# A change to a kernel

A Trainium2 kernel in raw Bass. Each change is traced through the code before it is run; then its result is given, and at the end why.

## The inputs

From the reference program:

~~~python
D_MODEL = 1024
BATCH = 1
SEQ = 256
DEPTH = 2
N_MIXERS = 4
HEAD_DIM = 64
N_HEADS = D_MODEL // HEAD_DIM
ROPE_THETA = 10000.0
RMS_EPS = 1e-6
NEG_INF = -1e30
ATTN_QBLOCK = 128
MOBA_BLOCK = 256
MOBA_TOPK = 3
MOBA_QCHUNK = 32
MLA_HEADS = N_HEADS
MLA_Q_LORA = 3 * D_MODEL // 8
MLA_KV_LORA = D_MODEL // 4
MLA_NOPE = HEAD_DIM
MLA_ROPE = HEAD_DIM // 2
MLA_V = HEAD_DIM
DIL_GROUPS = ((128, 1), (512, 4), (2048, 16))
DIL_HEADS = N_HEADS
DIL_BLOCK = 128
SB_HEADS = N_HEADS
SB_QBLOCK = 128
D_FF = ((8 * D_MODEL // 3 + 255) // 256) * 256
CONV_WIDTH = 3
CHUNK = 64
N_MIXERS_2 = 2
POOL_WINDOWS = (2, 4, 8, 16)
POOL_GROUPS = len(POOL_WINDOWS)
POOL_GW = D_MODEL // POOL_GROUPS
N_HEADS_2 = 16
HEAD_DIM_2 = D_MODEL // N_HEADS_2
LEFT_CHUNKS = 8
BAND_CHUNKS = LEFT_CHUNKS + 1
BAND = BAND_CHUNKS * CHUNK
REL_CLIP = 256
D_FF_2 = 2816
CONV_W = 3
N_A = (DEPTH + 1) // 2
N_B = DEPTH // 2
EPS = 1e-6
_drawn_inputs = setup_inputs
def setup_inputs(seed=0):
    out = dict(first_inputs(seed))
    for name, value in second_inputs(seed + 1).items():
        if name != "x":
            out[name + "_2"] = value
    return out
def setup_inputs(seed=0):
    import zlib
    import numpy as np
    out = dict(_drawn_inputs(seed))
    spreads = {}
    factors = {'norm_mix': 4.531,
     'b_q_norm': 8.0,
     'b_kv_norm': 8.0,
     'ffn_conv_b': 3.134,
     'mix_norm_2': 3.622,
     'ffn_norm_2': 3.356,
     'pool_b_2': 2.757,
     'attn_q_norm_2': 8.0,
     'attn_k_norm_2': 8.0,
     'attn_rel_bias_2': 5.712,
     'ffn_conv_b_2': 4.837}
    for name, (base, spread) in spreads.items():
        noise = np.random.default_rng([zlib.crc32(name.encode()), seed]).standard_normal(out[name].shape)
        drawn = base * np.exp(spread * noise) if base else spread * noise
        out[name] = jnp.asarray(drawn.astype(out[name].dtype))
    for name, factor in factors.items():
        out[name] = (out[name] * factor).astype(out[name].dtype)
    return out
~~~

## The kernel

This version passes the check below. Parts that the changes do not touch are left out, as marked.

~~~python
from contextlib import ExitStack
import numpy as np
import concourse.bass as bass
from concourse import mybir
F32 = mybir.dt.float32
F32R = mybir.dt.float32r
I32 = mybir.dt.int32
ALU = mybir.AluOpType
ACT = mybir.ActivationFunctionType
AX_X = mybir.AxisListType.X
S, D, KD = 256, 1024, 8
NF = 22
NG = 4
UNIT = 2048
RAW, RING = 3, 5
LOOK = 2
EPS = 1e-6
MAGIC = 1597463007.0
VECS = [("norm_mix", 16), ("norm_ffn", 16), ("norm_final", 8), ("mix_norm_2", 16), ("ffn_norm_2", 16),
        ("pool_b", 8), ("pool_scale", 8), ("b_q_norm", 3), ("b_kv_norm", 2), ("q_norm", 1), ("k_norm", 1),
        ("conv_w", 4 * 3 * NF), ("conv_b", 4 * NF)]
VEC_AT, VEC_N = {}, 0
for _name, _n in VECS:
    VEC_AT[_name] = VEC_N
    VEC_N += _n
CONSTS = [("ident", 128), ("cos0", 128), ("sin0", 128), ("cos1", 64), ("sin1", 64), ("mask0", 384),
          ("mask3", 384), ("icnt", 64)]
CON_AT, CON_N = {}, 0
for _name, _n in CONSTS:
    CON_AT[_name] = CON_N
    CON_N += _n
def unit_plan():
    plan = []
    def qkv(name):
        unit = lambda part, g: plan.append((name, part * 4 + g, KD, 256))
        unit(1, 0)
        unit(0, 0)
        for g in range(4):
            if g < 3:
                unit(1, g + 1)
                unit(0, g + 1)
            unit(2, g)
    def out(name):
        for m in range(4):
            plan.append((name, m, KD, 256))
    def ffn(layer):
        for i in range(11):
            plan.append((f"gate{layer}", i, KD, 256))
            plan.append((f"up{layer}", i, KD, 256))
        for m in range(4):
            for c, nk in enumerate((8, 8, 6)):
                plan.append((f"down{layer}_{c}", m, nk, 256))
# ... lines 53 to 69 left out
class Engine:
    def __init__(self, name, sem):
        self.name, self.sem, self.n, self.queue, self.seen = name, sem, 0, [], {}
    def wait(self, *tokens):
        for t in tokens:
            if t is None:
                continue
            sem, value = t
            if self.seen.get(id(sem), 0) < value:
                self.seen[id(sem)] = value
                self.queue.append(lambda e, sem=sem, value=value: e.wait_ge(sem, value))
    def do(self, fn, *tokens):
        self.wait(*tokens)
        self.n += 1
        self.queue.append(lambda e: fn(e).then_inc(self.sem, 1))
        return (self.sem, self.n)
    def quiet(self, fn, *tokens):
        self.wait(*tokens)
        self.queue.append(fn)
    def now(self):
        return (self.sem, self.n)
    def play(self, e):
        for fn in self.queue:
            fn(e)
def build(nc, dram, out):
    plan = unit_plan()
    with ExitStack() as ctx:
        def sb(name, shape, dt=F32, stack=ctx):
            return stack.enter_context(nc.sbuf_tensor(name, shape, dt))
        def sem(name):
            return ctx.enter_context(nc.semaphore(name))
        PE = Engine("pe", sem("s_pe"))
        AC = Engine("act", sem("s_act"))
        DV = Engine("dve", sem("s_dve"))
        PO = Engine("pool", sem("s_pool"))
        SP = Engine("sp", sem("s_sp"))
        s_raw = [sem(f"s_raw{i}") for i in range(RAW)]
        s_con, s_x, s_vec, s_out, s_x2 = (sem(f"s_{x}") for x in ("con", "x", "vec", "out", "x2"))
        s_bias = [sem("s_bias0"), sem("s_bias1")]
        raw = [sb(f"raw{i}", [128, UNIT]) for i in range(RAW)]
        whi = [sb(f"whi{i}", [128, UNIT], F32R) for i in range(RING)]
        wlo = [sb(f"wlo{i}", [128, UNIT], F32R) for i in range(RING)]
        xT = sb("xT", [128, KD, S])
        xh = sb("xh", [128, KD, S], F32R)
        xl = sb("xl", [128, KD, S], F32R)
        con = sb("con", [128, CON_N])
        vec = sb("vec", [128, VEC_N])
        ones = sb("ones", [128, 128])
        sq = sb("sq", [128, 2, S])
        ssum = sb("ssum", [128, 2, S])
        rb = sb("rb", [128, S])
        small = sb("small", [128, 16, 16])
        dg = sb("dg", [128, 2, 128])
        crs = sb("crs", [128, 2, 2, 64])
        rtmp = sb("rtmp", [128, 2, 256])
        ffn_mem = ExitStack()
        hh = sb("hh", [128, NF, S], F32R, ffn_mem)
        hl = sb("hl", [128, NF, S], F32R, ffn_mem)
        gp = [sb(f"gp{i}", [128, 2, S + 2], F32, ffn_mem) for i in range(2)]
        ssum2 = sb("ssum2", [128, 2, S], F32, ffn_mem)
        sq2 = sb("sq2", [128, 2, S], F32, ffn_mem)
        cts = [sb(f"ct{i}", [128, 2, S], F32, ffn_mem) for i in range(2)]
        ubs = [sb(f"ub{i}", [128, 2, S], F32, ffn_mem) for i in range(2)]
        hb = sb("hb", [128, 2, S], F32, ffn_mem)
        ffn_mem.close()
        att_mem = ExitStack()
        oh = sb("oh", [128, KD, S], F32R, att_mem)
        ol = sb("ol", [128, KD, S], F32R, att_mem)
        vv = sb("vv", [128, 2, D], F32, att_mem)
        n1 = sb("n1", [128, 2, 384], F32, att_mem)
        n2 = sb("n2", [128, 2, 384], F32, att_mem)
        scs = [sb(f"sc{i}", [128, 2, 384], F32, att_mem) for i in range(3)]
        pt = sb("pt", [128, 2, 384], F32, att_mem)
        two = ExitStack()
# ... lines 144 to 148 left out
        mla = ExitStack()
        qM = [sb(f"qM{i}", [96, 4, S], F32, mla) for i in range(2)]
        kM = [sb(f"kM{i}", [96, 4, S], F32, mla) for i in range(2)]
        cc = sb("cc", [128, 2, 672], F32, mla)
        kr = sb("kr", [128, 2, 32], F32, mla)
        ch, cl = oh[:, 3:8, :], ol[:, 3:8, :]
        mla.close()
        att_mem.close()
        pool_mem = ExitStack()
        ph = sb("ph", [128, KD, S + 16], F32, pool_mem)
        rb2 = sb("rb2", [128, S], F32, pool_mem)
        fix = [sb(f"fix{i}", [128, 2, 16], F32, pool_mem) for i in range(4)]
        pa = [sb(f"pa{i}", [128, 2, S + 16], F32, pool_mem) for i in range(5)]
        pool_mem.close()
        bank = [ctx.enter_context(nc.psum_tensor(f"bank{i}", [128, 512], F32)) for i in range(4)]
        SB = ctx.enter_context(nc.psum_tensor("SB", [128, 2, 512], F32))
        TB = ctx.enter_context(nc.psum_tensor("TB", [128, 2, 512], F32))
        def cst(name):
            n = dict(CONSTS)[name]
            return con[:, CON_AT[name]:CON_AT[name] + n]
        def vcol(name, i):
            return vec[:, VEC_AT[name] + i:VEC_AT[name] + i + 1]
        ident = cst("ident")
        t_x, t_x2, t_vec, t_con = (s_x, 16), (s_x2, 16), (s_vec, 16), (s_con, 16)
        SP.quiet(lambda e: e.dma_start(vec[:, :], dram["vec"]).then_inc(s_vec, 16))
        SP.quiet(lambda e: e.dma_start(xT[:, 0:4, :], dram["x"][:, 0:4, :]).then_inc(s_x, 16))
        t_ones = DV.do(lambda e: e.memset(ones[:, :], 1.0))
        hi_t, lo_t, used = {}, {}, {}
        stream = {"dma": 0, "hi": 0, "lo": 0}
        def load_unit():
            n = stream["dma"]
            if n >= len(plan):
                return
            name, i, nk, w = plan[n]
            SP.wait(lo_t.get(n - RAW))
            SP.quiet(lambda e: e.dma_start(raw[n % RAW][:, 0:nk * w], dram[name][i]).then_inc(s_raw[n % RAW], 16))
            stream["dma"] += 1
        def raw_here(n):
            return (s_raw[n % RAW], 16 * (n // RAW + 1))
        def split_hi():
            n = stream["hi"]
            if n >= len(plan) or (n >= RING and n - RING not in used):
                return False
            _, _, nk, w = plan[n]
            hi_t[n] = AC.do(lambda e: e.activation(whi[n % RING][:, 0:nk * w], raw[n % RAW][:, 0:nk * w], ACT.Copy),
                            raw_here(n), used.get(n - RING))
            stream["hi"] += 1
            return True
# ... lines 197 to 217 left out
        def catch_up():
            if stream["hi"] < lazy["n"] + LOOK + 2:
                split_hi()
            if stream["lo"] < min(stream["hi"], lazy["n"] + LOOK + 1):
                split_lo()
        def ready(n):
            while stream["lo"] <= n:
                if stream["hi"] <= stream["lo"]:
                    assert split_hi()
                split_lo()
        def unit(n):
            _, _, nk, w = plan[n]
            r = n % RING
            return (whi[r][:, 0:nk * w].rearrange("p (k n) -> p k n", k=nk),
                    wlo[r][:, 0:nk * w].rearrange("p (k n) -> p k n", k=nk))
        at = {"unit": 0}
        def next_unit():
            at["unit"] += 1
            return at["unit"] - 1
        free = [[] for _ in range(4)]
        turn = {"n": 0}
        held = set()
        def take():
            while True:
                b = turn["n"] % 4
                turn["n"] += 1
                if b not in held:
                    return b
        def hold():
            b = take()
            held.add(b)
            return b
        def three(po, ah, al, bh, bl, start, stop, tokens=(), done=False):
            PE.quiet(lambda e: e.matmul(po, ah, bh, start=start, stop=False, skip_group_check=True), *tokens)
            PE.quiet(lambda e: e.matmul(po, ah, bl, start=False, stop=False, skip_group_check=True))
            last = lambda e: e.matmul(po, al, bh, start=False, stop=stop, skip_group_check=True)
            if done:
                return PE.do(last)
            PE.quiet(last)
        def tensorT(n, b, k0, k1, ch_t, act_h, act_l, first, last, kk=0, mt=2):
            wh, wl = unit(n)
            po = bank[b][:, :].rearrange("p (m s) -> p m s", m=2)
            tok = None
            for k in range(k0, k1):
                for m in range(mt):
                    end = last and k == k1 - 1
                    waits = [hi_t[n], lo_t[n], *ch_t(k + kk)] + (free[b] if first and k == k0 and m == 0 else [])
                    tok = three(po[:, m, :], wh[:, k, m * 128:(m + 1) * 128], wl[:, k, m * 128:(m + 1) * 128],
                                act_h[:, k + kk, :], act_l[:, k + kk, :],
                                start=(first and k == k0 and m == 0), stop=end,
                                tokens=waits, done=(k == k1 - 1 and m == mt - 1))
            return tok
        x_t = [None] * KD
        xs_t = [[None, None] for _ in range(KD)]
        def split_x(k, gain, gi):
            g = vcol(gain, gi)
            a = AC.do(lambda e: e.activation(xh[:, k, :], xT[:, k, :], ACT.Copy, scale=g), x_t[k], t_vec, PE.now())
            d = DV.do(lambda e: e.scalar_tensor_tensor(out=xl[:, k, :], in0=xT[:, k, :], scalar=g,
                                                       in1=xh[:, k, :].bitcast(F32), op0=ALU.mult,
                                                       op1=ALU.subtract), a)
            xs_t[k] = [a, d]
        ss_t = {"t": None}
        sq_free = {"t": None}
        def squares(c):
            if c == 0:
                ss_t["t"] = AC.do(lambda e: e.activation(ssum[:, :, :], xT[:, 0:2, :], ACT.Square),
                                  x_t[0], x_t[1], PE.now())
                return
            a = AC.do(lambda e: e.activation(sq[:, :, :], xT[:, 2 * c:2 * c + 2, :], ACT.Square),
                      x_t[2 * c], x_t[2 * c + 1], sq_free["t"])
            ss_t["t"] = sq_free["t"] = DV.do(
                lambda e: e.tensor_tensor(ssum[:, :, :], ssum[:, :, :], sq[:, :, :], ALU.add), a, ss_t["t"])
        ss2 = {"t": None, "sq": None}
        def scaled_squares(c):
            dst = ssum2 if c == 0 else sq2
            for m in range(2):
                a = AC.do(lambda e, m=m: e.activation(dst[:, m, :], xT[:, 2 * c + m, :], ACT.Square,
                                                      scale=vcol("norm_final", 2 * c + m)), x_t[2 * c + m],
                          ss2["sq"], t_vec)
            ss2["t"] = a if c == 0 else DV.do(lambda e: e.tensor_tensor(ssum2[:, :, :], ssum2[:, :, :], sq2[:, :, :],
                                                                        ALU.add), a, ss2["t"])
            ss2["sq"] = ss2["t"] if c else None
        def rsqrt(v, y, t, tok):
            tok = DV.do(lambda e: e.tensor_scalar(t.bitcast(I32), v.bitcast(I32), 1, None,
                                                  ALU.logical_shift_right), tok)
            tok = DV.do(lambda e: e.tensor_scalar(y.bitcast(I32), t.bitcast(I32), -1.0, MAGIC, ALU.mult,
                                                  ALU.add), tok)
            for _ in range(3):
                tok = DV.do(lambda e: e.scalar_tensor_tensor(out=t, in0=y, scalar=-0.5, in1=v, op0=ALU.mult,
                                                             op1=ALU.mult), tok)
                tok = DV.do(lambda e: e.tensor_tensor(t, t, y, ALU.mult), tok)
                tok = DV.do(lambda e: e.scalar_tensor_tensor(out=y, in0=t, scalar=1.5, in1=y, op0=ALU.add,
                                                             op1=ALU.mult), tok)
            return tok
        s_free, tb_free = {"t": []}, {"t": []}
        rcol, rv, rt = small[:, 0, 0:2], small[:, 1, 0:2], small[:, 2, 0:2]
        r_t = {"col": None, "row": None}
        def token_sums(src, dst, tok):
            for h in range(2):
                for c in range(2):
                    fn = lambda e, h=h, c=c: e.matmul(dst[:, h:h + 1], src[:, c, h * 128:(h + 1) * 128],
                                                      ones[:, 0:1], start=(h == 0 and c == 0), stop=(c == 1),
                                                      skip_group_check=True)
                    if h == 1 and c == 1:
                        return PE.do(fn)
                    PE.quiet(fn, tok, t_ones, *s_free["t"])
        def rms_col():
            m = token_sums(ssum, SB[:, 0, :], ss_t["t"])
            v = DV.do(lambda e: e.tensor_scalar(rv, SB[:, 0, 0:2], 1.0 / D, EPS, ALU.mult, ALU.add), m, AC.now(),
                      PE.now())
            s_free["t"] = [v]
            r_t["col"] = rsqrt(rv, rcol, rt, v)
        def rms_row(col=None, row=None, q=0):
            col = rcol if col is None else col
            row = rb if row is None else row
            for h in range(2):
                t = DV.do(lambda e, h=h: e.tensor_scalar(dg[:, h, :], ident, col[:, h:h + 1], None, ALU.mult),
                          r_t["col"], t_con, PE.now())
            PE.quiet(lambda e: e.matmul(TB[:, q, 0:128], ones[:, :], dg[:, 0, :], start=True, stop=True,
                                        skip_group_check=True), t, *tb_free["t"])
            m = PE.do(lambda e: e.matmul(TB[:, q, 128:256], ones[:, :], dg[:, 1, :], start=True, stop=True,
                                         skip_group_check=True))
            r_t["row"] = DV.do(lambda e: e.tensor_copy(row[:, :], TB[:, q, 0:256]), m)
            tb_free["t"] = [r_t["row"]]
        def residual(b, c, tok, gain=None, gi=0, sums=True):
            r = DV.do(lambda e: e.tensor_tensor(xT[:, 2 * c:2 * c + 2, :].rearrange("p k s -> p (k s)"),
                                                bank[b][:, :], xT[:, 2 * c:2 * c + 2, :].rearrange("p k s -> p (k s)"),
                                                ALU.add), tok, *xs_t[2 * c], *xs_t[2 * c + 1], AC.now())
            free[b] = [r]
            x_t[2 * c] = x_t[2 * c + 1] = r
            if sums:
                squares(c)
            if sums == 2:
                scaled_squares(c)
            if gain:
                for k in (2 * c, 2 * c + 1):
                    split_x(k, gain, gi + k)
        def ffn(layer, func, next_gain, next_gi, sums=True):
            cw = lambda tap, f: vcol("conv_w", (layer * 3 + tap) * NF + f)
            cb = lambda f: vcol("conv_b", layer * NF + f)
            late = []
            xw = lambda k: xs_t[k]
            for i in range(2):
                pads = DV.do(lambda e, i=i: e.memset(gp[i][:, :, 0:2], 0.0), PE.now(), AC.now())
            conv = [None, None]
            hs_t = [[None, None] for _ in range(NF)]
            def evacuate(i, bg, bu, tg, tu, top):
                g, ct, ub = gp[i % 2], cts[i % 2], ubs[i % 2]
                rbb = rb[:, :].unsqueeze(1).to_broadcast([128, 2, S])
                pg = bank[bg][:, :].rearrange("p (m s) -> p m s", m=2)
                pu = bank[bu][:, :].rearrange("p (m s) -> p m s", m=2)
                d0 = DV.do(lambda e: e.tensor_tensor(g[:, :, 2:S + 2], pg, rbb, ALU.mult), tg, r_t["row"], pads,
                           conv_read.get(i - 2))
                free[bg] = [d0]
# ... lines 372 to 404 left out
                    def high():
                        tk["a"] = AC.do(lambda e: e.activation(hh[:, 2 * i:2 * i + 2, :], hb[:, :, :], ACT.Copy), d3)
                    def low():
                        d4 = DV.do(lambda e: e.tensor_tensor(hl[:, 2 * i:2 * i + 2, :], hb[:, :, :],
                                                             hh[:, 2 * i:2 * i + 2, :].bitcast(F32), ALU.subtract),
                                   tk["a"])
                        hs_t[2 * i] = hs_t[2 * i + 1] = [tk["a"], d4]
# ... lines 412 to 446 left out
        def natural(n, banks, act_h, act_l, act_t, halves=None):
# ... lines 448 to 450 left out
            for h in (range(2) if halves is None else halves):
# ... lines 452 to 454 left out
                for k in range(nk):
                    waits = [hi_t[n], lo_t[n], *act_t(k)] + (free[b] if k == 0 and new else [])
                    sl = slice(h * 128, (h + 1) * 128)
                    tok = three(po, act_h[:, k, sl], act_l[:, k, sl], wh[:, k, :], wl[:, k, :],
                                start=(k == 0), stop=(k == nk - 1), tokens=waits, done=(k == nk - 1))
                toks.append(tok)
            return toks
        def stat(i, j):
            return small[:, 3 + i, 4 * (j % 3):4 * (j % 3) + 4]
# ... lines 464 to 467 left out
        v_t = {}
        def scores(j, heads, scale, mask, m_t):
            sc, mxs, nms, lsum = scs[j % 3], stat(0, j), stat(1, j), stat(2, j)
            for a, (q, k, toks) in enumerate(heads):
# ... lines 472 to 487 left out
        def normalize(j):
            sc, lsum, linv = scs[j % 3], stat(2, j), stat(3, j)
            d = DV.do(lambda e: e.reciprocal(linv, lsum), p_t[j])
            for a in range(2):
                for h, sl in ((0, slice(0, 128)), (1, slice(128, 384))):
                    x = DV.do(lambda e, a=a, h=h, sl=sl: e.tensor_scalar(
                        sc[:, a, sl], sc[:, a, sl], linv[:, 2 * h + a:2 * h + a + 1], None, ALU.mult), d)
            p_t[j] = x
# ... lines 496 to 506 left out
        def values(j):
# ... lines 508 to 524 left out
            o_t[j] = [a_, d_]
        def project_out(gain, gi, sums=True):
            n0, n1_ = next_unit(), next_unit()
            bb = [None, None]
            st = {}
            ow = lambda k: o_t[k]
            def piece(ks):
                def run():
                    for k in ks:
                        if k == 0:
                            ahead(n0)
                            ahead(n1_)
                            st["b"] = (hold(), hold())
                        b0, b1 = st["b"]
                        st["t0"] = tensorT(n0, b0, k, k + 1, ow, oh, ol, k == 0, k == KD - 1)
                        st["t1"] = tensorT(n1_, b1, k, k + 1, ow, oh, ol, k == 0, k == KD - 1)
                return run
# ... lines 542 to 553 left out
            return (lambda ks: piece(ks)()), finish
        def heads_mixer(kind, gain, gi):
            last = {}
            rc = {}
            def begin():
                rms_col()
                if kind == 0:
                    for h in range(2):
                        for nm, c in (("cos0", 0), ("sin0", 1)):
                            rc["t"] = DV.do(lambda e, h=h, nm=nm, c=c: e.tensor_scalar(
                                crs[:, c, h, :], cst(nm)[:, h * 64:(h + 1) * 64], rcol[:, h:h + 1], None, ALU.mult),
                                r_t["col"], t_con)
            def group(g):
# ... lines 567 to 652 left out
                def bias():
                    if kind == 3:
                        load = (s_bias[0], 16 * (g + 1))
                        SP.wait(bw_free["t"], bm_t.get(g - 1))
                        SP.quiet(lambda e: e.dma_start(bw[0][:, :, :], dram["bias"][g]).then_inc(s_bias[0], 16))
                        m3 = cst("mask3")
                        p0 = PO.do(lambda e: e.tensor_tensor(
# ... lines 660 to 670 left out
            def pair_heads(j):
                g, c = j // 2, j % 2
                tk = [tt_t[g, 0], tt_t[g, 1]]
                return [(qT[g % 2][64 * a:64 * a + 64, c, :], kT[g % 2][64 * a:64 * a + 64, c, :], tk)
                        for a in range(2)]
            def mask_of(j):
                if kind == 0:
                    return cst("mask0").unsqueeze(1).to_broadcast([128, 2, 384]), [t_con]
                g, c = j // 2, j % 2
                return bm[g % 2][:, 2 * c:2 * c + 2, :], [bm_t[g]]
# ... lines 681 to 684 left out
            def slots_of(g):
                v = groups[g][0]
                if g == 3:
                    return [[v(2, 0)], [v(2, 1)], []]
                half, turn_over = groups[g + 1] = group(g + 1)
                return [[half(1, 0)], [half(1, 1)], [half(0, 0)], [half(0, 1), turn_over(1)], [v(2, 0)],
                        [turn_over(0), v(2, 1)]]
            sc_free[0] = sc_free[1] = sc_free[2] = [PE.now()]
            weave(slots_of, pair_heads, 0.125, mask_of, gain, gi, sc_read)
        def weave(slots_of, pair_heads, scale, mask_of, gain, gi, sc_read):
            def run(pieces):
                for p in pieces:
                    p()
# ... lines 698 to 732 left out
            finish()
        def latent_mixer(gain, gi):
            tcol = small[:, 12, 0:4]
            c_t = {}
# ... lines 737 to 850 left out
            def pair_heads(j):
                g, c = j // 2, j % 2
                tk = [tt_t[g, 0, c], tt_t[g, 1, c]]
                return [(qM[g % 2][:, 2 * c + a, :], kM[g % 2][:, 2 * c + a, :], tk) for a in range(2)]
            mask_of = lambda j: (cst("mask0").unsqueeze(1).to_broadcast([128, 2, 384]), [t_con])
            for p in sum(group(0), []):
                p()
            slots_of = lambda g: group(g + 1) if g < 3 else [[], [], []]
            weave(slots_of, pair_heads, 96 ** -0.5, mask_of, gain, gi, {})
        cs_t = {}
        def latent_chunks(tok, chunks):
            for c in chunks:
                b = take()
                for h in range(2):
                    m = PE.do(lambda e, h=h, c=c, b=b: e.transpose(bank[b][:, h * 128:(h + 1) * 128],
                                                                   cc[:, h, c * 128:(c + 1) * 128], ident),
                              tok, t_con, *free[b])
                g = vcol("b_q_norm", c) if c < 3 else vcol("b_kv_norm", c - 3)
                a = AC.do(lambda e, c=c, b=b, g=g: e.activation(ch[:, c, :], bank[b][:, 0:256], ACT.Copy, scale=g), m)
                d = DV.do(lambda e, c=c, b=b, g=g: e.scalar_tensor_tensor(
                    out=cl[:, c, :], in0=bank[b][:, 0:256], scalar=g, in1=ch[:, c, :].bitcast(F32), op0=ALU.mult,
                    op1=ALU.subtract), a)
                free[b] = [a, d]
                cs_t[c] = [a, d]
        def pool_mixer(next_gain, next_gi):
            n = next_unit()
            ready(n)
            t1 = token_sums(ssum, SB[:, 0, :], ss_t["t"])
            t2 = token_sums(ssum2, SB[:, 1, :], ss2["t"])
            z = PO.do(lambda e: e.memset(ph[:, :, 0:16], 0.0), PE.now(), AC.now(), DV.now())
            for i in range(5):
                z = PO.do(lambda e, i=i: e.memset(pa[i][:, :, 0:16], 0.0))
            gg, r2, rr = small[:, 4, 0:8], small[:, 5, 0:2], small[:, 6, 0:2]
            v = lambda name: vec[:, VEC_AT[name]:VEC_AT[name] + 8]
            t_gg = DV.do(lambda e: e.tensor_tensor(gg, v("norm_final"), v("mix_norm_2"), ALU.mult), t_vec, PE.now(),
                         AC.now())
            bs = small[:, 3, 0:8]
            t_bs = DV.do(lambda e: e.tensor_tensor(bs, v("pool_b"), v("pool_scale"), ALU.mult))
            t = DV.do(lambda e: e.tensor_scalar(rv, SB[:, 0, 0:2], 1.0 / D, EPS, ALU.mult, ALU.add), t1)
            t = rsqrt(rv, rcol, rt, t)
            t = DV.do(lambda e: e.tensor_tensor(rv, rcol, rcol, ALU.mult), t)
            t = DV.do(lambda e: e.tensor_tensor(rv, rv, SB[:, 1, 0:2], ALU.mult), t, t2)
            t = DV.do(lambda e: e.tensor_scalar(rv, rv, 1.0 / D, EPS, ALU.mult, ALU.add), t)
            s_free["t"] = [t]
            t = rsqrt(rv, r2, rt, t)
            r_t["col"] = DV.do(lambda e: e.tensor_tensor(rr, rcol, r2, ALU.mult), t)
            rms_row(rr, rb2, 0)
            t_both = r_t["row"]
            rms_row(rcol, rb, 1)
            order = (3, 1, 0, 2)
            h_t, y_t, xn_t = {}, {}, {}
            icnt = cst("icnt").rearrange("p (g s) -> p g s", g=4)
            bufs_of = {1: pa[0:2], 0: pa[2:3], 3: pa[3:5], 2: pa[3:5]}
            def normed(g):
                for k in (2 * g, 2 * g + 1):
                    h_t[g] = DV.do(lambda e, k=k: e.scalar_tensor_tensor(
                        out=ph[:, k, 16:S + 16], in0=xT[:, k, :], scalar=gg[:, k:k + 1], in1=rb2[:, :],
                        op0=ALU.mult, op1=ALU.mult), x_t[k], t_both, t_gg, PE.now())
            def windows(g):
                E = PO if g < 2 else DV
                h = ph[:, 2 * g:2 * g + 2, :]
                src, bufs = h, bufs_of[g]
                tok = h_t[g]
                for lvl in range(g + 1):
                    sh = 1 << lvl
                    dst = bufs[lvl % 2]
                    tok = E.do(lambda e, src=src, dst=dst, sh=sh: e.tensor_tensor(
                        dst[:, :, 16:S + 16], src[:, :, 16:S + 16], src[:, :, 16 - sh:S + 16 - sh], ALU.add),
                        tok, z, E.now())
                    src = dst
                return src, tok
            def differences(g, src, tok):
                h, f, w = ph[:, 2 * g:2 * g + 2, :], fix[g], 2 << g
                t0 = DV.do(lambda e: e.tensor_tensor(f[:, :, :], src[:, :, 16:32],
                                                    icnt[:, g, :].unsqueeze(1).to_broadcast([128, 2, 16]), ALU.mult),
                          tok, t_con)
                t0 = DV.do(lambda e: e.tensor_tensor(f[:, :, :], f[:, :, :], h[:, :, 16:32], ALU.subtract), t0)
                t1 = DV.do(lambda e: e.scalar_tensor_tensor(
                    out=h[:, :, 16:S + 16], in0=src[:, :, 16:S + 16], scalar=1.0 / w, in1=h[:, :, 16:S + 16],
                    op0=ALU.mult, op1=ALU.subtract), t0)
                y_t[g] = DV.do(lambda e: e.tensor_copy(h[:, :, 16:32], f[:, :, :]), t1)
            normed(1)
            normed(0)
            normed(3)
            w1, w0, w3 = windows(1), windows(0), windows(3)
            differences(3, *w3)
            differences(1, *w1)
            normed(2)
            differences(0, *w0)
            differences(2, *windows(2))
            wh, wl = unit(n)
            for g in order:
                a = AC.do(lambda e, g=g: e.activation(xh[:, 2 * g:2 * g + 2, :], ph[:, 2 * g:2 * g + 2, 16:S + 16],
                                                      ACT.Copy), y_t[g], PE.now())
                d = DV.do(lambda e, g=g: e.tensor_tensor(xl[:, 2 * g:2 * g + 2, :], ph[:, 2 * g:2 * g + 2, 16:S + 16],
                                                         xh[:, 2 * g:2 * g + 2, :].bitcast(F32), ALU.subtract), a)
                for k in (2 * g, 2 * g + 1):
                    xs_t[k] = [a, d]
            ready(n + 2)
            for k in range(KD):
                x_t[k] = DV.do(lambda e, k=k: e.scalar_tensor_tensor(
                    out=xT[:, k, :], in0=xT[:, k, :], scalar=vcol("norm_final", k), in1=rb[:, :], op0=ALU.mult,
                    op1=ALU.mult), r_t["row"], x_t[k], AC.now())
                x_t[k] = DV.do(lambda e, k=k: e.tensor_scalar(xT[:, k, :], xT[:, k, :], bs[:, k:k + 1], None,
                                                              ALU.add), t_bs, x_t[k])
            done_t = []
            for g in order:
                b = take()
                for k in (0, 1):
                    for m in range(2):
                        t = three(bank[b][:, m * 256:(m + 1) * 256], wh[:, 2 * g + k, m * 128:(m + 1) * 128],
                                  wl[:, 2 * g + k, m * 128:(m + 1) * 128], xh[:, 2 * g + k, :], xl[:, 2 * g + k, :],
                                  start=(k == 0 and m == 0), stop=(k == 1),
                                  tokens=[hi_t[n], lo_t[n], *xs_t[2 * g + k], *free[b]], done=(k == 1 and m == 1))
                done_t.append((g, b, t))
            used[n] = t
            for g, b, t in done_t:
                for m in range(2):
                    k = 2 * g + m
                    d = DV.do(lambda e, k=k, m=m, b=b: e.scalar_tensor_tensor(
                        out=xT[:, k, :], in0=bank[b][:, m * 256:(m + 1) * 256], scalar=vcol("pool_scale", k),
                        in1=xT[:, k, :], op0=ALU.mult, op1=ALU.add), t, x_t[k])
                    x_t[k] = d
                free[b] = [d]
            for c in range(4):
                squares(c)
                for k in (2 * c, 2 * c + 1):
                    split_x(k, next_gain, next_gi + k)
        load_unit()
        SP.quiet(lambda e: e.dma_start(xT[:, 4:8, :], dram["x"][:, 4:8, :]).then_inc(s_x2, 16))
        load_unit()
        load_unit()
        SP.quiet(lambda e: e.dma_start(con[:, :], dram["con"]).then_inc(s_con, 16))
        for k in range(KD):
            x_t[k] = t_x if k < 4 else t_x2
        for k in range(4):
            split_x(k, "norm_mix", k)
        ready(0)
        for k in range(4, KD):
            split_x(k, "norm_mix", k)
        ready(1)
        for c in range(4):
            squares(c)
        heads_mixer(0, "norm_ffn", 0)
        ffn(0, ACT.Gelu, "norm_mix", 8)
        latent_mixer("norm_ffn", 8)
        ffn(1, ACT.Gelu, None, 0, sums=2)
        pool_mixer("ffn_norm_2", 0)
        ffn(2, ACT.Silu, "mix_norm_2", 8)
        heads_mixer(3, "ffn_norm_2", 8)
        ffn(3, ACT.Silu, None, 0)
        SP.wait(*x_t)
        SP.quiet(lambda e: e.dma_start(out, xT[:, :, :]).then_inc(s_out, 16))
        SP.quiet(lambda e: e.wait_ge(s_out, 16))
        block = ctx.enter_context(nc.Block())
        @block.sync
        def _(e):
            SP.play(e)
        @block.scalar
        def _(e):
            AC.play(e)
        @block.vector
        def _(e):
            DV.play(e)
        @block.gpsimd
        def _(e):
            PO.play(e)
        @block.tensor
        def _(e):
            PE.play(e)
def lay_units(w, cols, nk=None):
    k, n = w.shape
    v = w.reshape(k // 128, 128, n // cols, cols)
    return np.ascontiguousarray(v.transpose(2, 1, 0, 3)).reshape(n // cols, 128, k // 128 * cols)
def chan(v):
    return np.ascontiguousarray(v.reshape(-1, 128).T)
def constants():
    def rope(dim):
        inv = np.float32(10000.0) ** (-np.arange(0, dim, 2, dtype=np.float32) / np.float32(dim))
        ang = np.arange(S, dtype=np.float32)[:, None] * inv[None, :].astype(np.float32)
        c, s = np.cos(ang).astype(np.float32), np.sin(ang).astype(np.float32)
        lay = lambda a: a.reshape(2, 128, dim).transpose(1, 0, 2).reshape(128, 2 * dim)
        return lay(np.concatenate([c, c], 1)), lay(np.concatenate([-s, s], 1))
    p = np.arange(128)[:, None]
    c0, s0 = rope(64)
    c1, s1 = rope(32)
    k0, k1 = np.arange(128)[None, :], np.arange(256)[None, :]
    big = np.float32(-1e30)
    mask0 = np.concatenate([np.where(k0 <= p, 0, big), np.where(k1 <= p + 128, 0, big)], 1)
    mask3 = np.concatenate([np.where(k0 // 64 <= p // 64, 0, big),
                            np.where(k1 // 64 <= (p + 128) // 64, 0, big)], 1)
    icnt = np.concatenate([1.0 / np.minimum(np.arange(16) + 1, w) for w in (2, 4, 8, 16)])[None].repeat(128, 0)
    return np.ascontiguousarray(np.concatenate([np.eye(128), c0, s0, c1, s1, mask0, mask3, icnt], 1),
                                dtype=np.float32)
def kernel(**inputs):
    import concourse.bacc as _bacc
    from concourse.bass_utils import run_bass_kernel_spmd as _run
    i = {k: np.asarray(v) for k, v in inputs.items()}
    a = {}
    a["x"] = i["x"][0].T.reshape(KD, 128, S).transpose(1, 0, 2)
    a["con"] = constants()
    a["vec"] = np.concatenate([
        chan(i["norm_mix"]), chan(i["norm_ffn"]), chan(i["norm_final"]), chan(i["mix_norm_2"]),
        chan(i["ffn_norm_2"]), chan(i["pool_b_2"]), chan(i["pool_scale_2"]), chan(i["b_q_norm"]),
        chan(i["b_kv_norm"]), chan(np.concatenate([i["attn_q_norm_2"], i["attn_q_norm_2"]], 1)),
        chan(np.concatenate([i["attn_k_norm_2"], i["attn_k_norm_2"]], 1)),
        chan(i["ffn_conv_w"]), chan(i["ffn_conv_w_2"]), chan(i["ffn_conv_b"]), chan(i["ffn_conv_b_2"])], 1)
    a["a_qkv"] = lay_units(i["a_w_qkv"][0], 256)
    a["a_o"] = lay_units(i["a_w_o"][0], 256)
    a["b_in"] = lay_units(i["b_w_in"][0][:, 0:512], 256)
    a["b_in2"] = lay_units(i["b_w_in"][0][:, 512:672], 160)
    a["b_uq"] = lay_units(i["b_w_uq"][0], 384)
    a["b_ukv"] = lay_units(i["b_w_ukv"][0], 512)
    a["b_o"] = lay_units(i["b_w_o"][0], 256)
    a["pool"] = i["pool_w_2"][0].reshape(8, 128, 256).transpose(1, 0, 2).reshape(1, 128, 2048)
    a["d_qkv"] = lay_units(i["attn_wqkv_2"][0], 256)
    a["d_o"] = lay_units(i["attn_wo_2"][0], 256)
    for layer in range(4):
        j = layer % 2
        g, u, d = (("ffn_w_gate", "ffn_w_up", "ffn_w_down"), ("ffn_w_gate_2", "ffn_w_val_2", "ffn_w_out_2"))[
            layer // 2]
        a[f"gate{layer}"] = lay_units(i[g][j], 256)
        a[f"up{layer}"] = lay_units(i[u][j], 256)
        for c, (k0, k1) in enumerate(((0, 1024), (1024, 2048), (2048, 2816))):
            a[f"down{layer}_{c}"] = lay_units(i[d][j][k0:k1], 256)
    idx = 384 + np.arange(128)[:, None] - np.arange(256)[None, :]
    a["bias"] = i["attn_rel_bias_2"][0][:, idx].reshape(4, 4, 128, 256).transpose(0, 2, 1, 3)
    a = {k: np.ascontiguousarray(v, dtype=v.dtype) for k, v in a.items()}
    nc = _bacc.Bacc("TRN2", target_bir_lowering=False, num_devices=1, dynamic_dma_scratch_size=1024)
    dram = {k: nc.dram_tensor(f"in_{k}", v.shape, mybir.dt.from_np(v.dtype), kind="ExternalInput").ap()
            for k, v in a.items()}
    out = nc.dram_tensor("out_0", (128, KD, S), F32, kind="ExternalOutput").ap()
    build(nc, dram, out)
    r = _run(nc, [{f"in_{k}": v for k, v in a.items()}], core_ids=[0])
    got = r.results[0]["out_0"]
    return np.ascontiguousarray(got.transpose(1, 0, 2).reshape(D, S).T).reshape(1, S, D)
~~~

## The check

Each version is built for the chip and then run in the instruction-level simulator with its race detector on. The run must end, and the outputs must be finite and agree with the reference within bounds. A version can fail by a data race, a semaphore race, a deadlock, NaN or inf, wrong values, a read of memory that it has not written, or a refusal by the build. The simulator fills memory that was never written with NaN and refuses most reads of bytes that still belong to an earlier tile. The race detector takes semaphore waits and drains, with what follows from them, as order. Queue order serves between TensorE's matmuls and transposes, except in the row-tile case below; on another engine it does not order a compute instruction's write after an earlier compute instruction's read, whatever the distance. It also counts as data races, when nothing orders them, two engines on one PSUM bank and 32-partition quadrant, reads included; two matmuls from different row tiles of one tiling mode into one bank and quadrant; and two Pool instructions in which different Q7 cores both read or both write the same 16 partitions, the cores being counted from each operand's start partition. A wait on an engine's compute instruction covers its earlier compute instructions. Most reads of SBUF or PSUM bytes last written under another tensor's name are refused, padding included.

## Change 1, to the kernel above

~~~diff
--- before.py
+++ after.py
@@ -24,7 +24,7 @@
     VEC_AT[_name] = VEC_N
     VEC_N += _n
 CONSTS = [("ident", 128), ("cos0", 128), ("sin0", 128), ("cos1", 64), ("sin1", 64), ("mask0", 384),
-          ("mask3", 384), ("icnt", 64)]
+          ("mask3", 384)]
 CON_AT, CON_N = {}, 0
 for _name, _n in CONSTS:
     CON_AT[_name] = CON_N
@@ -104,7 +104,7 @@
         PO = Engine("pool", sem("s_pool"))
         SP = Engine("sp", sem("s_sp"))
         s_raw = [sem(f"s_raw{i}") for i in range(RAW)]
-        s_con, s_x, s_vec, s_out, s_x2 = (sem(f"s_{x}") for x in ("con", "x", "vec", "out", "x2"))
+        s_con, s_x, s_vec, s_out, s_x2, s_win = (sem(f"s_{x}") for x in ("con", "x", "vec", "out", "x2", "win"))
         s_bias = [sem("s_bias0"), sem("s_bias1")]
         raw = [sb(f"raw{i}", [128, UNIT]) for i in range(RAW)]
         whi = [sb(f"whi{i}", [128, UNIT], F32R) for i in range(RING)]
@@ -131,6 +131,7 @@
         cts = [sb(f"ct{i}", [128, 2, S], F32, ffn_mem) for i in range(2)]
         ubs = [sb(f"ub{i}", [128, 2, S], F32, ffn_mem) for i in range(2)]
         hb = sb("hb", [128, 2, S], F32, ffn_mem)
+        wins = sb("wins", [128, NG, 384], F32, ffn_mem)
         ffn_mem.close()
         att_mem = ExitStack()
         oh = sb("oh", [128, KD, S], F32R, att_mem)
@@ -155,10 +156,7 @@
         mla.close()
         att_mem.close()
         pool_mem = ExitStack()
-        ph = sb("ph", [128, KD, S + 16], F32, pool_mem)
-        rb2 = sb("rb2", [128, S], F32, pool_mem)
-        fix = [sb(f"fix{i}", [128, 2, 16], F32, pool_mem) for i in range(4)]
-        pa = [sb(f"pa{i}", [128, 2, S + 16], F32, pool_mem) for i in range(5)]
+        zz = sb("zz", [128, 2, D], F32, pool_mem)
         pool_mem.close()
         bank = [ctx.enter_context(nc.psum_tensor(f"bank{i}", [128, 512], F32)) for i in range(4)]
         SB = ctx.enter_context(nc.psum_tensor("SB", [128, 2, 512], F32))
@@ -270,7 +268,7 @@
         x_t = [None] * KD
         xs_t = [[None, None] for _ in range(KD)]
         def split_x(k, gain, gi):
-            g = vcol(gain, gi)
+            g = vcol(gain, gi) if isinstance(gain, str) else gain[:, gi:gi + 1]
             a = AC.do(lambda e: e.activation(xh[:, k, :], xT[:, k, :], ACT.Copy, scale=g), x_t[k], t_vec, PE.now())
             d = DV.do(lambda e: e.scalar_tensor_tensor(out=xl[:, k, :], in0=xT[:, k, :], scalar=g,
                                                        in1=xh[:, k, :].bitcast(F32), op0=ALU.mult,
@@ -349,7 +347,7 @@
                 squares(c)
             if sums == 2:
                 scaled_squares(c)
-            if gain:
+            if gain is not None:
                 for k in (2 * c, 2 * c + 1):
                     split_x(k, gain, gi + k)
         def ffn(layer, func, next_gain, next_gi, sums=True):
@@ -872,110 +870,80 @@
                     op1=ALU.subtract), a)
                 free[b] = [a, d]
                 cs_t[c] = [a, d]
+        gg, bs = small[:, 7, 0:8], small[:, 8, 0:8]
+        def pool_gains():
+            v = lambda name: vec[:, VEC_AT[name]:VEC_AT[name] + 8]
+            DV.do(lambda e: e.tensor_tensor(gg, v("norm_final"), v("mix_norm_2"), ALU.mult), t_vec)
+            t = DV.do(lambda e: e.tensor_tensor(bs, v("pool_b"), v("pool_scale"), ALU.mult))
+            AC.wait(t)
+            SP.wait(PE.now(), AC.now(), DV.now(), PO.now())
+            SP.quiet(lambda e: e.dma_start(wins[:, :, :], dram["win"]).then_inc(s_win, 16))
         def pool_mixer(next_gain, next_gi):
             n = next_unit()
-            ready(n)
+            wh, wl = unit(n)
+            done_t = {}
+            def product(g):
+                b = take()
+                for k in (2 * g, 2 * g + 1):
+                    for h in range(2):
+                        sl = slice(h * 128, (h + 1) * 128)
+                        t = three(bank[b][:, h * 256:(h + 1) * 256], xh[:, k, sl], xl[:, k, sl], wh[:, k, :],
+                                  wl[:, k, :], start=(k == 2 * g and h == 0), stop=(k == 2 * g + 1),
+                                  tokens=[hi_t[n], lo_t[n], *xs_t[k], *free[b]],
+                                  done=(k == 2 * g + 1 and h == 1))
+                done_t[g] = (b, t)
+            product(0)
+            product(1)
             t1 = token_sums(ssum, SB[:, 0, :], ss_t["t"])
             t2 = token_sums(ssum2, SB[:, 1, :], ss2["t"])
-            z = PO.do(lambda e: e.memset(ph[:, :, 0:16], 0.0), PE.now(), AC.now(), DV.now())
-            for i in range(5):
-                z = PO.do(lambda e, i=i: e.memset(pa[i][:, :, 0:16], 0.0))
-            gg, r2, rr = small[:, 4, 0:8], small[:, 5, 0:2], small[:, 6, 0:2]
-            v = lambda name: vec[:, VEC_AT[name]:VEC_AT[name] + 8]
-            t_gg = DV.do(lambda e: e.tensor_tensor(gg, v("norm_final"), v("mix_norm_2"), ALU.mult), t_vec, PE.now(),
-                         AC.now())
-            bs = small[:, 3, 0:8]
-            t_bs = DV.do(lambda e: e.tensor_tensor(bs, v("pool_b"), v("pool_scale"), ALU.mult))
-            t = DV.do(lambda e: e.tensor_scalar(rv, SB[:, 0, 0:2], 1.0 / D, EPS, ALU.mult, ALU.add), t1)
-            t = rsqrt(rv, rcol, rt, t)
-            t = DV.do(lambda e: e.tensor_tensor(rv, rcol, rcol, ALU.mult), t)
-            t = DV.do(lambda e: e.tensor_tensor(rv, rv, SB[:, 1, 0:2], ALU.mult), t, t2)
-            t = DV.do(lambda e: e.tensor_scalar(rv, rv, 1.0 / D, EPS, ALU.mult, ALU.add), t)
-            s_free["t"] = [t]
-            t = rsqrt(rv, r2, rt, t)
-            r_t["col"] = DV.do(lambda e: e.tensor_tensor(rr, rcol, r2, ALU.mult), t)
-            rms_row(rr, rb2, 0)
-            t_both = r_t["row"]
-            rms_row(rcol, rb, 1)
-            order = (3, 1, 0, 2)
-            h_t, y_t, xn_t = {}, {}, {}
-            icnt = cst("icnt").rearrange("p (g s) -> p g s", g=4)
-            bufs_of = {1: pa[0:2], 0: pa[2:3], 3: pa[3:5], 2: pa[3:5]}
-            def normed(g):
+            product(2)
+            product(3)
+            used[n] = done_t[3][1]
+            va, ra, ta = small[:, 4, 0:4], small[:, 5, 0:4], small[:, 6, 0:4]
+            d = DV.do(lambda e: e.tensor_scalar(va[:, 0:2], SB[:, 0, 0:2], 1.0 / D, EPS, ALU.mult, ALU.add), t1)
+            d2 = DV.do(lambda e: e.tensor_scalar(va[:, 2:4], SB[:, 1, 0:2], 1.0 / D, None, ALU.mult), t2)
+            s_free["t"] = [d, d2]
+            d = DV.do(lambda e: e.scalar_tensor_tensor(out=va[:, 2:4], in0=va[:, 0:2], scalar=EPS, in1=va[:, 2:4],
+                                                       op0=ALU.mult, op1=ALU.add), d, d2)
+            r_t["col"] = rsqrt(va, ra, ta, d)
+            rms_row(ra, rb, 0)
+            z_t = {}
+            for g in range(NG):
+                b, t = done_t[g]
+                for h in range(2):
+                    z_t[g] = AC.do(lambda e, g=g, h=h, b=b: e.activation(
+                        zz[:, h, g * 256:(g + 1) * 256], bank[b][:, h * 256:(h + 1) * 256], ACT.Copy,
+                        scale=ra[:, 2 + h:3 + h]), t, r_t["col"], PE.now())
+                free[b] = [z_t[g]]
+            t_win = (s_win, 16)
+            for g in range(NG):
+                b = take()
+                for m in range(2):
+                    ch_ = slice(g * 256 + m * 128, g * 256 + (m + 1) * 128)
+                    PE.quiet(lambda e, g=g, m=m, b=b, ch_=ch_: e.matmul(
+                        bank[b][:, m * 256:(m + 1) * 256], zz[:, 0, ch_], wins[:, g, 0:256], start=(m == 0),
+                        stop=False, skip_group_check=True), z_t[g], t_win, *free[b])
+                    t = PE.do(lambda e, g=g, m=m, b=b, ch_=ch_: e.matmul(
+                        bank[b][:, m * 256 + 128:(m + 1) * 256], zz[:, 1, ch_], wins[:, g, 256:384], start=False,
+                        stop=True, skip_group_check=True))
+                done_t[g] = (b, t)
+            for g in range(NG):
+                b, t = done_t[g]
+                two_ = xT[:, 2 * g:2 * g + 2, :]
+                rbb = rb[:, :].unsqueeze(1).to_broadcast([128, 2, S])
+                d = DV.do(lambda e: e.tensor_tensor(two_, two_, rbb, ALU.mult), r_t["row"], *xs_t[2 * g],
+                          *xs_t[2 * g + 1], AC.now())
                 for k in (2 * g, 2 * g + 1):
-                    h_t[g] = DV.do(lambda e, k=k: e.scalar_tensor_tensor(
-                        out=ph[:, k, 16:S + 16], in0=xT[:, k, :], scalar=gg[:, k:k + 1], in1=rb2[:, :],
-                        op0=ALU.mult, op1=ALU.mult), x_t[k], t_both, t_gg, PE.now())
-            def windows(g):
-                E = PO if g < 2 else DV
-                h = ph[:, 2 * g:2 * g + 2, :]
-                src, bufs = h, bufs_of[g]
-                tok = h_t[g]
-                for lvl in range(g + 1):
-                    sh = 1 << lvl
-                    dst = bufs[lvl % 2]
-                    tok = E.do(lambda e, src=src, dst=dst, sh=sh: e.tensor_tensor(
-                        dst[:, :, 16:S + 16], src[:, :, 16:S + 16], src[:, :, 16 - sh:S + 16 - sh], ALU.add),
-                        tok, z, E.now())
-                    src = dst
-                return src, tok
-            def differences(g, src, tok):
-                h, f, w = ph[:, 2 * g:2 * g + 2, :], fix[g], 2 << g
-                t0 = DV.do(lambda e: e.tensor_tensor(f[:, :, :], src[:, :, 16:32],
-                                                    icnt[:, g, :].unsqueeze(1).to_broadcast([128, 2, 16]), ALU.mult),
-                          tok, t_con)
-                t0 = DV.do(lambda e: e.tensor_tensor(f[:, :, :], f[:, :, :], h[:, :, 16:32], ALU.subtract), t0)
-                t1 = DV.do(lambda e: e.scalar_tensor_tensor(
-                    out=h[:, :, 16:S + 16], in0=src[:, :, 16:S + 16], scalar=1.0 / w, in1=h[:, :, 16:S + 16],
-                    op0=ALU.mult, op1=ALU.subtract), t0)
-                y_t[g] = DV.do(lambda e: e.tensor_copy(h[:, :, 16:32], f[:, :, :]), t1)
-            normed(1)
-            normed(0)
-            normed(3)
-            w1, w0, w3 = windows(1), windows(0), windows(3)
-            differences(3, *w3)
-            differences(1, *w1)
-            normed(2)
-            differences(0, *w0)
-            differences(2, *windows(2))
-            wh, wl = unit(n)
-            for g in order:
-                a = AC.do(lambda e, g=g: e.activation(xh[:, 2 * g:2 * g + 2, :], ph[:, 2 * g:2 * g + 2, 16:S + 16],
-                                                      ACT.Copy), y_t[g], PE.now())
-                d = DV.do(lambda e, g=g: e.tensor_tensor(xl[:, 2 * g:2 * g + 2, :], ph[:, 2 * g:2 * g + 2, 16:S + 16],
-                                                         xh[:, 2 * g:2 * g + 2, :].bitcast(F32), ALU.subtract), a)
+                    d = DV.do(lambda e, k=k: e.tensor_scalar(xT[:, k, :], xT[:, k, :], vcol("norm_final", k),
+                                                             bs[:, k:k + 1], ALU.mult, ALU.add))
+                for m, k in ((0, 2 * g), (1, 2 * g + 1)):
+                    x_t[k] = DV.do(lambda e, k=k, m=m, b=b: e.scalar_tensor_tensor(
+                        out=xT[:, k, :], in0=bank[b][:, m * 256:(m + 1) * 256], scalar=vcol("pool_scale", k),
+                        in1=xT[:, k, :], op0=ALU.mult, op1=ALU.add), t)
+                free[b] = [x_t[2 * g + 1]]
                 for k in (2 * g, 2 * g + 1):
-                    xs_t[k] = [a, d]
-            ready(n + 2)
-            for k in range(KD):
-                x_t[k] = DV.do(lambda e, k=k: e.scalar_tensor_tensor(
-                    out=xT[:, k, :], in0=xT[:, k, :], scalar=vcol("norm_final", k), in1=rb[:, :], op0=ALU.mult,
-                    op1=ALU.mult), r_t["row"], x_t[k], AC.now())
-                x_t[k] = DV.do(lambda e, k=k: e.tensor_scalar(xT[:, k, :], xT[:, k, :], bs[:, k:k + 1], None,
-                                                              ALU.add), t_bs, x_t[k])
-            done_t = []
-            for g in order:
-                b = take()
-                for k in (0, 1):
-                    for m in range(2):
-                        t = three(bank[b][:, m * 256:(m + 1) * 256], wh[:, 2 * g + k, m * 128:(m + 1) * 128],
-                                  wl[:, 2 * g + k, m * 128:(m + 1) * 128], xh[:, 2 * g + k, :], xl[:, 2 * g + k, :],
-                                  start=(k == 0 and m == 0), stop=(k == 1),
-                                  tokens=[hi_t[n], lo_t[n], *xs_t[2 * g + k], *free[b]], done=(k == 1 and m == 1))
-                done_t.append((g, b, t))
-            used[n] = t
-            for g, b, t in done_t:
-                for m in range(2):
-                    k = 2 * g + m
-                    d = DV.do(lambda e, k=k, m=m, b=b: e.scalar_tensor_tensor(
-                        out=xT[:, k, :], in0=bank[b][:, m * 256:(m + 1) * 256], scalar=vcol("pool_scale", k),
-                        in1=xT[:, k, :], op0=ALU.mult, op1=ALU.add), t, x_t[k])
-                    x_t[k] = d
-                free[b] = [d]
-            for c in range(4):
-                squares(c)
-                for k in (2 * c, 2 * c + 1):
                     split_x(k, next_gain, next_gi + k)
+                squares(g)
         load_unit()
         SP.quiet(lambda e: e.dma_start(xT[:, 4:8, :], dram["x"][:, 4:8, :]).then_inc(s_x2, 16))
         load_unit()
@@ -994,7 +962,8 @@
         heads_mixer(0, "norm_ffn", 0)
         ffn(0, ACT.Gelu, "norm_mix", 8)
         latent_mixer("norm_ffn", 8)
-        ffn(1, ACT.Gelu, None, 0, sums=2)
+        pool_gains()
+        ffn(1, ACT.Gelu, gg, 0, sums=2)
         pool_mixer("ffn_norm_2", 0)
         ffn(2, ACT.Silu, "mix_norm_2", 8)
         heads_mixer(3, "ffn_norm_2", 8)
@@ -1039,9 +1008,15 @@
     mask0 = np.concatenate([np.where(k0 <= p, 0, big), np.where(k1 <= p + 128, 0, big)], 1)
     mask3 = np.concatenate([np.where(k0 // 64 <= p // 64, 0, big),
                             np.where(k1 // 64 <= (p + 128) // 64, 0, big)], 1)
-    icnt = np.concatenate([1.0 / np.minimum(np.arange(16) + 1, w) for w in (2, 4, 8, 16)])[None].repeat(128, 0)
-    return np.ascontiguousarray(np.concatenate([np.eye(128), c0, s0, c1, s1, mask0, mask3, icnt], 1),
+    return np.ascontiguousarray(np.concatenate([np.eye(128), c0, s0, c1, s1, mask0, mask3], 1),
                                 dtype=np.float32)
+def windows():
+    src, dst = np.arange(S)[:, None], np.arange(S)[None, :]
+    both = []
+    for w in (2, 4, 8, 16):
+        a = np.where((src <= dst) & (src > dst - w), 1.0 / np.minimum(dst + 1, w), 0.0) - np.eye(S)
+        both.append(np.concatenate([a[0:128], a[128:256, 128:256]], 1))
+    return np.ascontiguousarray(np.stack(both, 1), dtype=np.float32)
 def kernel(**inputs):
     import concourse.bacc as _bacc
     from concourse.bass_utils import run_bass_kernel_spmd as _run
@@ -1049,6 +1024,7 @@
     a = {}
     a["x"] = i["x"][0].T.reshape(KD, 128, S).transpose(1, 0, 2)
     a["con"] = constants()
+    a["win"] = windows()
     a["vec"] = np.concatenate([
         chan(i["norm_mix"]), chan(i["norm_ffn"]), chan(i["norm_final"]), chan(i["mix_norm_2"]),
         chan(i["ffn_norm_2"]), chan(i["pool_b_2"]), chan(i["pool_scale_2"]), chan(i["b_q_norm"]),
~~~

### Trace

1. Hunks in order.
- `CONSTS` loses `icnt`, so `con` goes from 1344 to 1280 columns.
- New semaphore `s_win`.
- `wins` [128, 4, 384] F32 is added at the end of `ffn_mem`.
- `pool_mem` now holds only `zz` [128, 2, 1024].
- `split_x` accepts an AP gain, and `residual` tests `gain is not None`.
- `gg` and `bs` move to `small` rows 7 and 8. `pool_gains` computes both and starts the DMA into `wins`.
- `pool_mixer` is rewritten: products on the four banks, sums in SB, `va/ra/ta` in `small` rows 4 to 6, `zz` by ScalarE, window matmuls, then an in-place update of xT.
- `ffn(1)` is called with `gg`. On the host, `windows()` and `a["win"]` are added.

2. Space. Outside the stacks, in bytes per partition: rings 106496, xT/xh/xl 24576, con 5120, vec 1788, ones 512, sq and ssum 4096, rb/small/dg/crs 4096, rtmp 2048; total 148732. The FFN stack was 63520 and is now 69664. The sum of 218396 stays about 10 KB under 224 KiB less the kernel's 1024-byte scratch. The size of `two` is not printed, but this change does not touch it. Space closes.

3. Do the gains reach their readers? `gg` is written on VectorE after `t_vec`, then `bs`. `AC.wait(t)` on the `bs` token covers both. In `split_x`, ScalarE reads `gg` after that wait, and VectorE's reading instruction waits on `a`, which lies behind it. Rows 7 and 8 lie outside `stat` (rows 3 to 6) and `tcol` (row 12). Any use of them in the left-out latent lines is not visible. `ffn`'s passing of `next_gain` is also left out.

4. Who writes `wins`? The DMA follows `SP.wait(PE.now(), AC.now(), DV.now(), PO.now())`, so the attention tensors on those bytes are finished. Each tracked instruction needs only earlier SP loads, so no cycle forms. The bytes of `wins` on the stack belong to no other FFN tensor. The first reader carries `t_win = (s_win, 16)`. The host array is [128, 4, 384], as the tensor is.

5. `ready(n)` is gone. Are `hi_t[n]` and `lo_t[n]` set? The calls in `ffn` that split the units ahead are left out, so nothing printed shows a missing key.

6. Product, g=0: k=0, h=0 has start=True and clears the bank's bits; h=1 writes columns 256:512 with clear bits and overwrites; k=1 accumulates. Operands are xh[:, k, sl] [128, 128] and wh[:, k, :] [128, 256]. The waits cover the hi and lo halves, `xs_t[k]` and `free[b]`. g=3 uses k=6 and 7. The four consecutive `take()` calls give four banks when none is held.

7. Statistics. `va[0:2]` = ss/D + EPS. `va[2:4]` = ss2/D + EPS·va[0:2]. The old factor rcol·r2 equals 1/sqrt(ss2/D + EPS·v), the same quantity. Each dependent step passes `d` or `d2`. SB slots 0 and 1 are separate 2 KiB banks, and each is read after its own PE token. `rms_row(ra, rb, 0)` uses columns 0:2, the first norm. The algebra holds.

8. `zz` lies over the first 8192 bytes of `hh`. ScalarE writes it after `PE.now()` and `r_t["col"]`, so the down-projection reads are done. Partition p of half h is token h·128+p, and scale `ra[:, 2 + h]` matches. Each window matmul waits on `z_t[g]`, and `free[b] = [z_t[g]]` covers both ScalarE reads.

9. Window matmuls: m=0 with start=True writes columns 0:256; the second adds to 128:256, the block with source and destination both in 128:256; m=1 finds clear bits at 256:512 and overwrites. The omitted block (source ≥128, destination <128) is zero by causality. The PSUM groups are right.

10. The closing loop, g=0. `d = DV.do(lambda e: e.tensor_tensor(two_, two_, rbb, ALU.mult), ...)` waits on row, xs and `AC.now()`. Which chunk does it touch? `Engine.do` only stores the lambda, and `play` runs it after `build` has traced everything. `two_` is a local of `pool_mixer` rebound for each g, and unlike `k`, `m` and `b` it is not bound as a default. At play time all four lambdas see g=3's `two_`, xT[:, 6:8, :]. Chunks 6 and 7 are multiplied by rb four times, chunks 0 to 5 never. That is finite and wrong on every schedule.

11. Next in the same loop: `d = DV.do(... e.tensor_scalar(xT[:, k, :], xT[:, k, :], vcol("norm_final", k), bs[:, k:k + 1], ...))` has no tokens. Then `x_t[k] = DV.do(... out=xT[:, k, :] ... in1=xT[:, k, :] ..., t)` has only `t`, a PE token of the window matmuls. For g=0 the queue is: tensor_scalar k=0, tensor_scalar k=1, wait on PE, scalar_tensor_tensor k=0. Does anything order the last after the first? The PE token hangs on `z_t`, `t_win` and `free`, all issued before these VectorE instructions. The variable `d` is never passed on. So the write of xT[:, 0, :] follows an unordered read of the same bytes by tensor_scalar, and reads what that instruction wrote.

12. Can queue order stand in? The check says that, outside TensorE, it does not order a write after an earlier read at any distance. The Trainium skill's Vector engine page adds that the DRAIN does not make a same-engine read-after-write safe. For k=1 the gap is one instruction. In g=3 the late-bound multiply also precedes tensor_scalar k=6 on the same bytes with no wait. The fault is a data race, present for every k.

13. Does the late binding of step 10 race before this? For g=0 the multiply on chunks 6:8 waits on `AC.now()`, whose `zz` instructions follow PE products that waited on `xs_t[6]` and `xs_t[7]`. For g=1 and g=2, `AC.now()` includes the split and squares of the previous g, issued behind its updates. Those multiplies are ordered, so the first race remains the one in step 11.

14. Weighing: two faults are certain. The unordered in-place updates of xT are met while the pool mixer runs, before outputs are compared; the wrong row scaling of xT would show only in that comparison. A data race is the forecast, with wrong values behind it.

Verdict before the run: it fails with a data race (chance of passing: 2 in 100).

### Result

The version failed with a data race.

~~~text
RaceCondition: Single-core race (core 0)
READ(xT) without proper synchronization with prior op WRITE(xT) which is DVE instruction #697, but this READ is only synchronized with DVE instructions through #695.
Prior Instruction I-3208 : DVE TensorScalarPtr out=[dt.float32@xT_set:[[2048, 128], [1, 256]]] in=[dt.float32@xT_set:[[2048, 128], [1, 256]], dt.float32@vec_set+32:[[447, 128], [1, 1]], dt.float32@small_set+128:[[256, 128], [1, 1]]] op0=AluOpType.mult reverse0=False op1=AluOpType.add reverse1=False apply_transpose=False is_tensor_scalar_addr=False is_scalar_tensor_tensor=False is_tensor_tensor_scan=False negate_second_output=False  update:S[s_dve]++1
Current Instruction I-3211 : DVE TensorScalarPtr wait:S[s_pe]>=459 out=[dt.float32@xT_set:[[2048, 128], [1, 256]]] in=[dt.float32@bank0_set:[[512, 128], [1, 256]], dt.float32@vec_set+80:[[447, 128], [1, 1]], dt.float32@xT_set:[[2048, 128], [1, 256]]] op0=AluOpType.mult reverse0=False op1=AluOpType.add reverse1=False apply_transpose=False is_tensor_scalar_addr=False is_scalar_tensor_tensor=True is_tensor_tensor_scan=False negate_second_output=False  update:S[s_dve]++1
~~~

## Trying a fix

Step 11 found it: I-3208, DVE #697, is the k=0 `tensor_scalar`; I-3211 is the k=0 update, whose `s_pe` wait covers DVE only through #695. The repair passes `d` along the chain, and binds `two_` for the slip of step 10.

~~~diff
--- before.py
+++ after.py
@@ -932,13 +932,13 @@
                 two_ = xT[:, 2 * g:2 * g + 2, :]
                 rbb = rb[:, :].unsqueeze(1).to_broadcast([128, 2, S])
-                d = DV.do(lambda e: e.tensor_tensor(two_, two_, rbb, ALU.mult), r_t["row"], *xs_t[2 * g],
+                d = DV.do(lambda e, two_=two_, rbb=rbb: e.tensor_tensor(two_, two_, rbb, ALU.mult), r_t["row"], *xs_t[2 * g],
                           *xs_t[2 * g + 1], AC.now())
                 for k in (2 * g, 2 * g + 1):
                     d = DV.do(lambda e, k=k: e.tensor_scalar(xT[:, k, :], xT[:, k, :], vcol("norm_final", k),
-                                                             bs[:, k:k + 1], ALU.mult, ALU.add))
+                                                             bs[:, k:k + 1], ALU.mult, ALU.add), d)
                 for m, k in ((0, 2 * g), (1, 2 * g + 1)):
                     x_t[k] = DV.do(lambda e, k=k, m=m, b=b: e.scalar_tensor_tensor(
                         out=xT[:, k, :], in0=bank[b][:, m * 256:(m + 1) * 256], scalar=vcol("pool_scale", k),
-                        in1=xT[:, k, :], op0=ALU.mult, op1=ALU.add), t)
+                        in1=xT[:, k, :], op0=ALU.mult, op1=ALU.add), t, d)
                 free[b] = [x_t[2 * g + 1]]
                 for k in (2 * g, 2 * g + 1):
~~~

Each `tensor_scalar` now waits on the instruction before it, and both updates wait on the last one, so every in-place step on xT is ordered. The bound `two_` scales each pair of chunks once. All new tokens name earlier VectorE instructions, so no cycle forms, and space is unchanged. The remaining risk lies after the pool mixer: reuse of the bytes of `zz` and `wins` rests partly on left-out waits, and the outputs have not been compared yet. Chance of passing: 85 in 100.

The patched version passed the check.

The run confirms that the three edits of the one hunk together pass the check, the comparison of outputs included; none was tested alone, and the patched version was not run on a chip. The patch cures the race and the late binding. It adds a little more order than needed: the k=1 `tensor_scalar` and the k=0 update each wait on an instruction that touches another chunk. Binding `rbb` changes no value. No part of the change is given up. One detail before the patch is to be corrected: the order through DVE #695 does not come from the `s_pe` wait of I-3211. It comes from the wait of the g=0 multiply on `r_t["row"]`, the copy that ends `rms_row`, on which none of the matmuls behind `t` waits.

## Why change 1 failed

The check's rule decides the case: on VectorE, queue order does not stand for completion. Before the change, each update of `xT[:, k, :]` in the pool mixer received `x_t[k]` from the one before it, and the stored lambdas bound `k`, `m` and `b`.

On a chip, the Vector engine page says the DRAIN does not make a read-after-write safe, but it measured that one intervening DVE op removed the stale read. Here the k=1 `tensor_scalar` stands between, so harm from the named pair is unclear. The late-bound `two_` would give wrong values anyway (not run).

The trace in hindsight. The forecast was right. Step 11 decided it: it gave the exact g=0, k=0 pair and showed that `t` cannot cover the earlier `tensor_scalar`. Constants recomputed: 1280 columns of `con`, 447 of `vec`, 148732, 63520, 69664 and 218396 bytes all hold. The second fault, the late binding of `two_` in step 10, is real in the code and mended in the patched version; no run shows its effect alone. The patched version leaves the space, the `wins` load, the dropped `ready(n)`, the folded `va` arithmetic and the window matmuls unchanged, so those doubts are settled for the check. Steps 3 and 5 rested on left-out lines of `latent_mixer` and `ffn`, and said so.

To carry over. When instructions on one engine other than TensorE update the same bytes in turn, see that each is ordered after the one before it, by a wait, by what follows from waits, or by a drain. Of the waiting engine's own work, a token of another engine covers only what its instruction was itself ordered after. Check also that a name which a later pass of the loop binds to something else is bound as a default in any lambda that is stored and run after the loop.
